# A change to a kernel

A Trainium2 kernel in Tile for eight cores. Each change is traced through the code before it is run; then its result is given, and at the end why.

## The inputs

From the reference program:

~~~python
D_MODEL = 1024
BATCH = 1
SEQ = 256
DEPTH = 2
EPS = 1e-6
ROPE_THETA = 10000.0
BLOCK = 128
MLA_HEADS = 4
MLA_Q_RANK = 256
MLA_KV_RANK = 128
MLA_NOPE = 128
MLA_ROPE = 64
MLA_V = 128
MLA_QK = MLA_NOPE + MLA_ROPE
MLA_WIDTH = MLA_HEADS * MLA_V
SWA_HEADS = 8
SWA_KV_HEADS = 2
SWA_HEAD_DIM = 64
WINDOW = 128
SWA_WIDTH = SWA_HEADS * SWA_HEAD_DIM
MIX_WIDTH = MLA_WIDTH + SWA_WIDTH
IN_SPLITS = (MLA_Q_RANK, MLA_KV_RANK, MLA_ROPE,
             SWA_HEADS * SWA_HEAD_DIM, SWA_KV_HEADS * SWA_HEAD_DIM, SWA_KV_HEADS * SWA_HEAD_DIM)
IN_COLS = sum(IN_SPLITS)
D_FF = 2816
kernel_name = "hybrid_mla_swa_sink_macaron"
_drawn_inputs = setup_float32
def setup_float32(seed: int = 0) -> dict:
    key = jax.random.key(0)
    ks = iter(jax.random.split(key, 32))
    def w(shape, fan_in):
        return jax.random.normal(next(ks), shape, jnp.float32) * (fan_in ** -0.5)
    def gain(shape):
        return 1.0 + 0.02 * jax.random.normal(next(ks), shape, jnp.float32)
    L = DEPTH
    return {
        "x": jax.random.normal(next(ks), (BATCH, SEQ, D_MODEL), jnp.float32),
        "ffn1_norm": gain((L, D_MODEL)),
        "ffn1_w_gate": w((L, D_MODEL, D_FF), D_MODEL),
        "ffn1_w_up": w((L, D_MODEL, D_FF), D_MODEL),
        "ffn1_w_down": w((L, D_FF, D_MODEL), D_FF),
        "mix_norm": gain((L, D_MODEL)),
        "w_in": w((L, D_MODEL, IN_COLS), D_MODEL),
        "mla_q_a_norm": gain((L, MLA_Q_RANK)),
        "mla_w_q_b": w((L, MLA_Q_RANK, MLA_HEADS * MLA_QK), MLA_Q_RANK),
        "mla_kv_a_norm": gain((L, MLA_KV_RANK)),
        "mla_w_kv_b": w((L, MLA_KV_RANK, MLA_HEADS * (MLA_NOPE + MLA_V)), MLA_KV_RANK),
        "mla_q_norm": gain((L, MLA_QK)),
        "mla_k_norm": gain((L, MLA_QK)),
        "swa_q_norm": gain((L, SWA_HEAD_DIM)),
        "swa_k_norm": gain((L, SWA_HEAD_DIM)),
        "swa_sinks": 0.5 * jax.random.normal(next(ks), (L, SWA_HEADS), jnp.float32),
        "mla_out_norm": gain((L, MLA_WIDTH)),
        "swa_out_norm": gain((L, SWA_WIDTH)),
        "w_o": w((L, MIX_WIDTH, D_MODEL), MIX_WIDTH),
        "ffn2_norm": gain((L, D_MODEL)),
        "ffn2_w_gate": w((L, D_MODEL, D_FF), D_MODEL),
        "ffn2_w_up": w((L, D_MODEL, D_FF), D_MODEL),
        "ffn2_w_down": w((L, D_FF, D_MODEL), D_FF),
    }
def setup_float32(seed=0):
    import zlib
    import numpy as np
    out = dict(_drawn_inputs(seed))
    spreads = {}
    factors = {'ffn1_norm': 4.358,
     'mla_q_a_norm': 6.119,
     'mla_kv_a_norm': 3.104,
     'mla_q_norm': 6.181,
     'mla_k_norm': 6.209,
     'swa_q_norm': 6.41,
     'swa_k_norm': 6.016,
     'swa_sinks': 30.481,
     'mla_out_norm': 11.49,
     'swa_out_norm': 11.419,
     'ffn2_norm': 7.879}
    for name, (base, spread) in spreads.items():
        noise = np.random.default_rng([zlib.crc32(name.encode()), seed]).standard_normal(out[name].shape)
        drawn = base * np.exp(spread * noise) if base else spread * noise
        out[name] = __import__('jax').numpy.asarray(drawn.astype(out[name].dtype))
    for name, factor in factors.items():
        out[name] = (out[name] * factor).astype(out[name].dtype)
    return out
def setup_inputs():
    return {k: jnp.asarray(v).astype(jnp.bfloat16) for k, v in setup_float32(0).items()}
~~~

## The kernel

This version passes the check below. Lines that stand in the diff are not repeated here, as marked.

~~~python
import numpy as np
import ml_dtypes
from concourse import mybir
import concourse.bass as bass
BF = mybir.dt.bfloat16
F16 = mybir.dt.float16
F32 = mybir.dt.float32
ALU = mybir.AluOpType
ACTF = mybir.ActivationFunctionType
AXX = mybir.AxisListType.X
CORES = ("core_a", "core_b", "hbm")
EPS = 1e-6
FT = (128, 128, 96)
def input_shard_spec():
    return {
        "ffn1_w_gate": (None, None, CORES),
        "ffn1_w_up": (None, None, CORES),
        "ffn1_w_down": (None, CORES, None),
        "ffn2_w_gate": (None, None, CORES),
        "ffn2_w_up": (None, None, CORES),
        "ffn2_w_down": (None, CORES, None),
        "mla_w_q_b": (None, None, ("core_a", "core_b")),
        "mla_w_kv_b": (None, None, ("core_a", "core_b")),
        "swa_sinks": (None, CORES),
    }
def _consts():
    p = np.arange(128)
    ident = np.eye(128, dtype=np.float32)
    neg = np.float32(-1e30)
    prev = np.where(p[None, :] > p[:, None], 0.0, neg)
    diag = np.where(p[None, :] <= p[:, None], 0.0, neg)
    fold = np.zeros((128, 128), np.float32)
    for i in range(64):
        for a in (i, i + 64):
            for b in (i, i + 64):
                fold[a, b] = 1.0
    blk = np.zeros((128, 128), np.float32)
    blk[:64, :64] = 1.0
    blk[64:, 64:] = 1.0
    cb = np.concatenate([ident, prev, diag, fold, blk], 1).astype(ml_dtypes.bfloat16)
    pos = np.arange(256, dtype=np.float32)
    inv = (1.0 / (np.float32(10000.0) ** (np.arange(0, 64, 2, dtype=np.float32) / 64))).astype(np.float32)
    ang = (pos[:, None] * inv[None, :]).astype(np.float32)
    cos, sin = np.cos(ang).T, np.sin(ang).T
    trig = np.concatenate([cos, cos, -sin, sin], 0).astype(np.float32)
    return cb, np.ascontiguousarray(trig)
def kernel(tc, ins, outs):
    nc = tc.nc
    out = outs[0]
    V, S, T, G = nc.vector, nc.scalar, nc.tensor, nc.gpsimd
    cb_np, trig_np = _consts()
    cb_d = nc.inline_tensor(cb_np, name="cst_bf")
    trig_d = nc.inline_tensor(trig_np, name="cst_trig")
    pid = nc.sync.partition_id()
    S.preload_act_table_set("natural_log_exp_and_others")
    with (
        tc.sbuf_pool(name="w", bufs=1) as wp,
        tc.sbuf_pool(name="wk", bufs=2) as wk,
        tc.psum_pool(name="pa", bufs=4) as pa,
# ... lines 60 to 106 stand in the diff
            nc.sync.dma_start(out=t[0:96, 2, :], in_=src[256:352, :])
# ... lines 108 to 124 stand in the diff
            G.tensor_copy(q[:, :, 224:256], q[:, :, 128:160])
            if l == 0:
                q32 = wp.tile([128, 2, 256], F32, name="WQB32")
                G.tensor_copy(q32[:], q[:])
                q = q32
            WQB[l] = q
            kv = wp.tile([128, 192], BF, name=f"WKV{l}")
            nc.sync.dma_start(out=kv[:, 0:128], in_=ins["mla_w_kv_b"][l][:, 0:128])
            nc.sync.dma_start(out=kv[:, 128:192], in_=ins["mla_w_kv_b"][l][:, bass.ds((pid % 2) * 64 + 128, 64)])
            if l == 0:
                kv32 = wp.tile([128, 192], F32, name="WKV32")
# ... lines 136 to 153 stand in the diff
                V.memset(t[:], val)
            else:
                V.tensor_copy(t[:], src)
            return t[:]
        ones = const("ones", BF, 1.0)
        ones16 = const("ones16", F16, 1.0)
        halves16 = const("halves16", F16, 0.5)
        ident16 = const("ident16", F16, src=ident)
        blk16 = const("blk16", F16, src=blkm)
        fold = {0: const("fold32", F32, src=foldm), 1: const("fold16", F16, src=foldm)}
        epst = wp.tile([128, 1], F32, name="epst")
        V.memset(epst[:], EPS)
        def rsq(o, i, scale=1.0, bias=None):
            if bias is None:
                S.activation(o, i, ACTF.Ln, scale=scale)
            else:
                S.activation(o, i, ACTF.Ln, scale=scale, bias=bias)
# ... lines 171 to 190 stand in the diff
            S.activation(sq[:], tp[:], ACTF.Square)
            mp = ps.tile([128, 128], F32, name="mp0", tag="s")
            for dt in range(8):
# ... lines 194 to 231 stand in the diff
        for (l, s) in stages:
            for h in range(2):
                k = (l, s, h)
                RS[k] = wp.tile([128, 8, 16 if s == "mx" else 128], F32 if (l, s) == (0, "f1") else F16, name=f"RS{l}{s}{h}")
                if (l, s) == stages[-1]:
                    AGX[k] = wp.tile([128, 1024], BF, name=f"AGX{l}{s}{h}")
                elif (l, s) == stages[0]:
                    AGX[k] = wp.tile([128, 8, 2, 8, 16], F16, name=f"AGX{l}{s}{h}")
                else:
                    AGX[k] = wp.tile([128, 8, 1, 8, 16], F16, name=f"AGX{l}{s}{h}")
        shared = [t[:] for d in (RS, AGX) for t in d.values()]
        with tc.collective(replica_groups=[list(range(8))], shared_outs=shared, sems=24) as cc:
            sems = iter(cc.sems)
            def a2a(dst, src):
                sem = next(sems)
                cc.remote_dma_broadcast_einops(dst, src, remote_sem=sem, rearrange="R p S f -> S p R f")
                cc.wait_inc(sem, 16, acquire=[dst])
            def ag(dst, src, pat="R p f -> S p R f"):
                sem = next(sems)
                cc.remote_dma_broadcast_einops(dst, src, remote_sem=sem, repeat=pat)
                cc.wait_inc(sem, 16, acquire=[dst])
            def ffn_up(l, w, h, xins, rB):
                g = pa.tile([128, 384], F32, name="g", tag="a")
                u = pa.tile([128, 384], F32, name="u", tag="a")
                for dst, W in ((g, WG[l, w]), (u, WU[l, w])):
                    for t in range(3):
                        for dt in range(8):
                            xs = xins(dt)
                            for j, xx in enumerate(xs):
                                T.matmul(dst[:, 128 * t:128 * t + 128], W[:, dt, 128 * t:128 * t + 128], xx,
                                         start=(dt == 0 and j == 0), stop=(dt == 7 and j == len(xs) - 1))
# ... lines 263 to 289 stand in the diff
                Y = wk.tile([128, 8, 8, 16], F32 if first else F16, name="Y1" if first else "Y", tag="big" if first else "Y", bufs=1 if first else 2)
                for half in range(2):
                    d = pd.tile([128, 4, 128], F32, name="d", tag="d")
                    for j in range(4):
                        dt = 4 * half + j
                        for t in range(3):
                            P = FT[t]
                            for q, a in enumerate(aa):
                                T.matmul(d[:, j, :], WD[l, w][0:P, t, 128 * dt:128 * dt + 128], a[0:P, 128 * t:128 * t + 128],
                                         start=(t == 0 and q == 0), stop=(t == 2 and q == len(aa) - 1))
                    ov = Y[:, :, 4 * half:4 * half + 4, :].rearrange("p s d j -> p d s j")
                    iv = d[:].rearrange("p d (s j) -> p d s j", j=16)
                    if half == 0:
                        S.activation(ov, iv, ACTF.Copy)
                    else:
                        V.tensor_copy(ov, iv)
                a2a(RS[l, f"f{w}", h][:], Y[:].rearrange("p s d j -> p s (d j)"))
            def ffn_sum(l, w, h):
                r = RS[l, f"f{w}", h]
                if (l, w) == (0, 1):
                    p = wk.tile([128, 128], F32, name="psum1", bufs=1)
                    V.tensor_reduce(p[:], r[:].rearrange("p r f -> p f r"), AXX, ALU.add)
                    return p
                p = ps.tile([128, 128], F32, name="sum", tag="s")
                for R in range(8):
                    T.matmul(p[:], ident16, r[:, R, :], start=(R == 0), stop=(R == 7))
                return p
            def resid(k, p, c, gcol):
                l, s, h = k
                pv = p[:].rearrange("p (d j) -> p d j", j=16)
                xn = wk.tile([128, 8, 16], F32, name=f"xn{h}")
                V.scalar_tensor_tensor(xn[:], pv, c, X[h][:], ALU.mult, ALU.add)
                X[h] = xn
                if gcol is None:
                    xs = wk.tile([128, 8, 16], BF, name="xs")
                    V.tensor_copy(xs[:], xn[:])
                    tp = pa.tile([16, 8, 128], BF, name="tpo", tag="a")
                    for dt in range(8):
                        T.transpose(tp[:, dt, :], xs[:, dt, :], ident)
                    ob = wk.tile([16, 8, 128], BF, name="ob", tag="Y")
                    S.activation(ob[:, 0:4, :], tp[:, 0:4, :], ACTF.Copy)
                    V.tensor_copy(ob[:, 4:8, :], tp[:, 4:8, :])
                    ag(AGX[k][:], ob[:].rearrange("p a n -> p (a n)"), "R j f -> S (R j) f")
                    nc.sync.dma_start(out=out[0, 128 * h:128 * h + 128, :], in_=AGX[k][:])
                    return
                sq = wk.tile([128, 8, 16], BF, name="sq")
                S.activation(sq[:], xn[:], ACTF.Square)
                xg = wk.tile([128, 8, 16], F32, name="xg")
                V.tensor_tensor(xg[:], xn[:], bc(gc[:, gcol:gcol + 8], 16), ALU.mult)
                mp = ps.tile([128, 16], F32, name="mp", tag="s")
                for dt in range(8):
                    T.matmul(mp[:], ones, sq[:, dt, :], start=(dt == 0), stop=(dt == 7))
                r = wk.tile([128, 16], F32, name="r")
                rsq(r[:], mp[:], 1.0 / 1024, epst[:])
                rb = r[:].unsqueeze(1).to_broadcast([128, 8, 16])
                if (l, s) == (0, "f1"):
                    V.tensor_tensor(xg[:], xg[:], rb, ALU.mult)
                    hs = wk.tile([128, 2, 8, 16], F16, name="hs2")
                    V.tensor_copy(hs[:, 0], xg[:])
                    V.tensor_tensor(hs[:, 1], xg[:], hs[:, 0], ALU.subtract)
                    ag(AGX[k][:].rearrange("p r q d j -> p r (q d j)"), hs[:].rearrange("p q d j -> p (q d j)"))
                else:
                    hs = wk.tile([128, 8, 16], F16, name="hs")
                    V.tensor_tensor(hs[:], xg[:], rb, ALU.mult)
                    ag(AGX[k][:].rearrange("p r q d j -> p r (q d j)"), hs[:].rearrange("p d j -> p (d j)"))
            KN, KR, KS, VM, VS = {}, {}, {}, {}, {}
            for l in range(2):
                D = F32 if l == 0 else F16
                KN[l] = wp.tile([128, 256], D, name=f"KN{l}")
                KR[l] = wp.tile([128, 256], D, name=f"KR{l}")
                KS[l] = wp.tile([128, 256], D, name=f"KS{l}")
                for h in range(2):
                    VM[l, h] = wp.tile([128, 64], F16, name=f"VM{l}{h}")
                    VS[l, h] = wp.tile([128, 64], F16, name=f"VS{l}{h}")
            def mix_attn(l, h):
                D = F32 if l == 0 else F16
                sx = str(l)
                xg = AGX[l, "f1", h]
                nx = 2 if l == 0 else 1
                W = WIN[l]
                hs = slice(128 * h, 128 * h + 128)
                def proj(dst, o):
                    for dt in range(8):
                        for q in range(nx):
                            T.matmul(dst, W[:, dt, o:o + 128], xg[:, :, q, dt, :], start=(dt == 0 and q == 0), stop=(dt == 7 and q == nx - 1))
                a1 = pa.tile([128, 384], F32, name="a1p", tag="a")
                for i, o in ((0, 448), (1, 576), (2, 704)):
                    proj(a1[:, 128 * i:128 * i + 128], o)
                a0 = pa.tile([128, 512], F32, name="a0", tag="a")
                for i, o in ((2, 256), (0, 0), (1, 128), (3, 384)):
                    proj(a0[:, 128 * i:128 * i + 128], o)
                sqs = wk.tile([128, 384], F16, name="sqs")
                S.activation(sqs[:], a1[:], ACTF.Square, scale=SQ)
                rp = wk.tile([128, 384], D, name="rp" + sx, tag="rp")
                V.tensor_tensor(rp[:], a1[:], TR[l][:, h].rearrange("p a n -> p (a n)"), ALU.mult)
                s1 = ps.tile([128, 256], F32, name="s1", tag="s")
                T.matmul(s1[:], halves16, sqs[:, 0:256], start=True, stop=True)
                rqk = wk.tile([128, 256], F32, name="rqk")
                rsq(rqk[:], s1[:], SS / 64, epst[:])
                sqc = wk.tile([128, 384], F16, name="sqc")
                S.activation(sqc[:], a0[:, 0:384], ACTF.Square, scale=SQ)
                cq = wk.tile([128, 2, 128], D, name="cq" + sx, tag="cq")
                for i in range(2):
                    S.activation(cq[:, i, :], a0[:, 128 * i:128 * i + 128], ACTF.Copy, scale=gc[:, 48 + 2 * l + i:49 + 2 * l + i])
                s2 = ps.tile([128, 256], F32, name="s2", tag="s")
                T.matmul(s2[:, 128:256], ones16, sqc[:, 256:384], start=True, stop=True)
                for i in range(2):
                    T.matmul(s2[:, 0:128], ones16, sqc[:, 128 * i:128 * i + 128], start=(i == 0), stop=(i == 1))
                ru = wk.tile([128, 128], F32, name="ru")
                rsq(ru[:], s2[:, 128:256], SS / 128, epst[:])
                ckv = wk.tile([128, 128], D, name="ckv" + sx, tag="ckv")
                V.scalar_tensor_tensor(ckv[:], a0[:, 256:384], gc[:, 52 + l:53 + l], ru[:], ALU.mult, ALU.mult)
                tq = wk.tile([128, 128], F32, name="tq")
                V.tensor_scalar(tq[:], s2[:, 0:128], EPS / 256, EPS * EPS / SS, ALU.mult, ALU.add)
                vt = wk.tile([64, 128], F16, name="vt")
                V.tensor_copy(vt[:], a0[0:64, 384:512])
# ... lines 406 to 413 stand in the diff
                        T.matmul(b0[:, 128 * i:128 * i + 128], WQB[l][:, k, 128 * i:128 * i + 128], cq[:, k, :], start=(k == 0), stop=(k == 1))
                T.matmul(b0[:, 256:384], WKV[l][:, 0:128], ckv[:], start=True, stop=True)
                T.matmul(b0[:, 384:448], ckv[:], WKV[l][:, 128:192], start=True, stop=True)
                sq2 = wk.tile([128, 384], F16, name="sq2")
                S.activation(sq2[:], b0[:, 0:384], ACTF.Square, scale=SQ)
                S.activation(VM[l, h][:], b0[:, 384:448], ACTF.Copy)
                s3 = ps.tile([128, 256], F32, name="s3", tag="s")
                T.matmul(s3[:, 0:128], ones16, sq2[:, 0:128], start=True, stop=False)
                T.matmul(s3[:, 0:128], halves16, sq2[:, 128:256], start=False, stop=True)
                T.matmul(s3[:, 128:256], ones16, sq2[:, 256:384], start=True, stop=False)
                T.matmul(s3[:, 128:256], halves16, sqs[:, 256:384], start=False, stop=True)
                qsw = wk.tile([128, 128], D, name="qsw" + sx, tag="qsw")
                V.tensor_tensor(qsw[:], rp[:, 0:128], rqk[:, 0:128], ALU.mult)
                V.tensor_tensor(KS[l][:, hs], fo[:, 0:128], rqk[:, 128:256], ALU.mult)
                qt = wk.tile([128, 2, 128], F32, name="qt")
                V.tensor_tensor(qt[:].rearrange("p a n -> p (a n)"), b0[:, 0:256], TQ[l][:, h].rearrange("p a n -> p (a n)"), ALU.mult)
                rq_ = wk.tile([128, 128], F32, name="rq_")
                V.scalar_tensor_tensor(rq_[:], s3[:, 0:128], 1.0 / 192, tq[:], ALU.mult, ALU.add)
                rsq(rq_[:], rq_[:], SS)
                qf = wk.tile([128, 2, 128], D, name="qf" + sx, tag="qf")
                V.tensor_tensor(qf[:], qt[:], rq_[:].unsqueeze(1).to_broadcast([128, 2, 128]), ALU.mult)
                rk = wk.tile([128, 128], F32, name="rk")
# ... lines 436 to 441 stand in the diff
                T.matmul(sc[:, 1, 0:nk], ident, maskp[:, 256 - nk:256], start=False, stop=True)
                T.matmul(sc[:, 0, 0:nk], qf[:, 0, :], KN[l][:, 0:nk], start=True, stop=False)
                T.matmul(sc[:, 0, 0:nk], qf[:, 1, :], KR[l][:, 0:nk], start=False, stop=False)
                T.matmul(sc[:, 0, nk - 128:nk], ident, maskp[:, 128:256], start=False, stop=True)
                nm = wk.tile([128, 2], F32, name="nm")
                V.tensor_reduce(nm[:], sc[:, :, 0:nk], AXX, ALU.max, negate=True)
                V.tensor_tensor(nm[:, 1:2], nm[:, 1:2], nsink[:, l:l + 1], ALU.min)
                p = wk.tile([128, 2, 256], F16, name="p")
                sm = wk.tile([128, 3], F32, name="sm")
                S.activation(p[:, 0, 0:nk], sc[:, 0, 0:nk], ACTF.Exp, bias=nm[:, 0:1], accum_out=sm[:, 0:1])
                S.activation(p[:, 1, 0:nk], sc[:, 1, 0:nk], ACTF.Exp, bias=nm[:, 1:2], accum_out=sm[:, 1:2])
                S.activation(sm[:, 2:3], sink[:, l:l + 1], ACTF.Exp, bias=nm[:, 1:2])
                V.tensor_tensor(sm[:, 1:2], sm[:, 1:2], sm[:, 2:3], ALU.add)
                rs = wk.tile([128, 2], F32, name="rs")
# ... lines 456 to 461 stand in the diff
                        T.transpose(pt[:, i, kb, :], p[:, i, 128 * kb:128 * kb + 128], ident16)
                pT = wk.tile([128, 2, 2, 128], F16, name="pT")
                S.activation(pT[:, 0, 0:h + 1], pt[:, 0, 0:h + 1], ACTF.Copy)
                V.tensor_copy(pT[:, 1, 0:h + 1], pt[:, 1, 0:h + 1])
                av = ps.tile([128, 128], F32, name="av", tag="s")
                for i, VV in ((0, VM), (1, VS)):
                    for kb in range(h + 1):
                        T.matmul(av[64 * i:64 * i + 64, :], VV[l, kb][:], pT[:, i, kb, :], start=(kb == 0), stop=(kb == h))
# ... lines 470 to 475 stand in the diff
                S.activation(sq[:], r[:], ACTF.Square, scale=SQ)
                og = wk.tile([128, 8, 16], F32, name="og", tag="xg")
                V.tensor_tensor(og[:], r[:], bc(gout[:, 8 * l:8 * l + 8], 16), ALU.mult)
                so = ps.tile([128, 16], F32, name="so", tag="s")
                for R in range(8):
                    T.matmul(so[:], blk16, sq[:, R, :], start=(R == 0), stop=(R == 7))
                ro = wk.tile([128, 16], F32, name="ro")
                rsq(ro[:], so[:], SS / 512, epst[:])
                mixed = wk.tile([128, 8, 16], F16, name="mixed")
                V.tensor_tensor(mixed[:], og[:], ro[:].unsqueeze(1).to_broadcast([128, 8, 16]), ALU.mult)
                po = pd.tile([128, 128], F32, name="po", tag="d")
                for dt in range(8):
                    for R in range(8):
                        T.matmul(po[:, 16 * dt:16 * dt + 16], WO[l][:, R, 128 * dt:128 * dt + 128], mixed[:, R, :], start=(R == 0), stop=(R == 7))
                return po
            def ffn_in(l, w, h):
                if (l, w) == (0, 1):
# ... lines 493 to 516 stand in the diff
~~~

## The check

Each version is built for the chip and then run in the instruction-level simulator with its race detector on. The run must end, and the outputs must be finite and agree with the reference within bounds. A version can fail by a data race, a semaphore race, a deadlock, NaN or inf, wrong values, a read of memory that it has not written, or a refusal by the build. The simulator fills memory that was never written with NaN and refuses most reads of bytes that still belong to an earlier tile. Tile gives a tile its slot at its first write; tiles of one tag take their slots in the order in which the code first writes them, while other ready work may be reordered; a deadlock over slots is found when the kernel is built. The race detector takes semaphore waits and drains, with what follows from them, as order. Queue order serves between TensorE's matmuls and transposes, except in the row-tile case below; on another engine it does not order a compute instruction's write after an earlier compute instruction's read, whatever the distance. It also counts as data races, when nothing orders them, two engines on one PSUM bank and 32-partition quadrant, reads included; two matmuls from different row tiles of one tiling mode into one bank and quadrant; and two Pool instructions in which different Q7 cores both read or both write the same 16 partitions, the cores being counted from each operand's start partition. A wait on an engine's compute instruction covers its earlier compute instructions. Most reads of SBUF or PSUM bytes last written under another tensor's name are refused, padding included.

## Change 1, to the kernel above

~~~diff
--- before.py
+++ after.py
@@ -60,47 +60,48 @@
         tc.psum_pool(name="pd", bufs=2) as pd,
         tc.psum_pool(name="ps", bufs=2) as ps,
     ):
-        xt = []
-        for b in range(2):
-            t = wp.tile([128, 1024], BF, name=f"xt{b}")
-            nc.sync.dma_start(out=t[:], in_=ins["x"][0, 128 * b:128 * b + 128, :])
-            xt.append(t)
-        cb = wp.tile([128, 640], BF, name="cb")
-        nc.scalar.dma_start(out=cb[:], in_=cb_d[:, :])
-        ident, maskp, foldm, blkm = cb[:, 0:128], cb[:, 128:384], cb[:, 384:512], cb[:, 512:640]
         NR = 72
         rows = wp.tile([NR, 128], BF, name="rows")
         V.memset(rows[:], 0.0)
-        rq = nc.scalar
-        def ld(r, n, ap, c0=0, c1=128):
-            rq.dma_start(out=rows[r:r + n, c0:c1], in_=ap)
-        ld(0, 16, ins["ffn1_norm"][:, :].rearrange("l (a p) -> (l a) p", p=128))
-        ld(16, 16, ins["mix_norm"][:, :].rearrange("l (a p) -> (l a) p", p=128))
-        ld(32, 16, ins["ffn2_norm"][:, :].rearrange("l (a p) -> (l a) p", p=128))
-        ld(48, 4, ins["mla_q_a_norm"][:, :].rearrange("l (a p) -> (l a) p", p=128))
-        ld(52, 2, ins["mla_kv_a_norm"][:, :])
-        ld(54, 2, ins["mla_q_norm"][:, 0:128])
-        ld(56, 2, ins["mla_k_norm"][:, 0:128])
-        for r0, nm, o in ((58, "mla_q_norm", 128), (60, "mla_k_norm", 128), (62, "swa_q_norm", 0), (64, "swa_k_norm", 0)):
-            ld(r0, 2, ins[nm][:, o:o + 64], 0, 64)
-            ld(r0, 2, ins[nm][:, o + 32:o + 64], 64, 96)
-            ld(r0, 2, ins[nm][:, o:o + 32], 96, 128)
+        xt = [wp.tile([128, 1024], BF, name=f"xt{b}") for b in range(2)]
+        cb = wp.tile([128, 640], BF, name="cb")
+        nc.sync.dma_start(out=xt[0][:], in_=ins["x"][0, 0:128, :])
+        nc.scalar.dma_start(out=cb[:], in_=cb_d[:, :])
+        rows0 = wp.tile([8, 128], BF, name="rows0")
+        nc.scalar.dma_start(out=rows0[:], in_=ins["ffn1_norm"][0].rearrange("(a p) -> a p", p=128))
+        ident, maskp, foldm, blkm = cb[:, 0:128], cb[:, 128:384], cb[:, 384:512], cb[:, 512:640]
         rows2 = wp.tile([16, 128], BF, name="rows2")
-        rq.dma_start(out=rows2[:, 0:64], in_=ins["mla_out_norm"][:, :].rearrange("l (a p) -> (l a) p", p=64))
-        rq.dma_start(out=rows2[:, 64:128], in_=ins["swa_out_norm"][:, :].rearrange("l (a p) -> (l a) p", p=64))
         sk = wp.tile([1, 2], BF, name="sk")
-        rq.dma_start(out=sk[:], in_=ins["swa_sinks"][:, :].rearrange("l o -> o l"))
         trig = wp.tile([128, 256], F32, name="trig")
-        rq.dma_start(out=trig[:], in_=trig_d[:, :])
+        def load_rows():
+            def ld(r, n, ap, c0=0, c1=128):
+                nc.sync.dma_start(out=rows[r:r + n, c0:c1], in_=ap)
+            ld(0, 16, ins["ffn1_norm"][:, :].rearrange("l (a p) -> (l a) p", p=128))
+            ld(16, 16, ins["mix_norm"][:, :].rearrange("l (a p) -> (l a) p", p=128))
+            ld(32, 16, ins["ffn2_norm"][:, :].rearrange("l (a p) -> (l a) p", p=128))
+            ld(48, 4, ins["mla_q_a_norm"][:, :].rearrange("l (a p) -> (l a) p", p=128))
+            ld(52, 2, ins["mla_kv_a_norm"][:, :])
+            ld(54, 2, ins["mla_q_norm"][:, 0:128])
+            ld(56, 2, ins["mla_k_norm"][:, 0:128])
+            for r0, nm, o in ((64, "mla_q_norm", 128), (66, "mla_k_norm", 128), (68, "swa_q_norm", 0), (70, "swa_k_norm", 0)):
+                ld(r0, 2, ins[nm][:, o:o + 64], 0, 64)
+            V.tensor_copy(rows[64:72, 64:96], rows[64:72, 32:64])
+            V.tensor_copy(rows[64:72, 96:128], rows[64:72, 0:32])
+            nc.sync.dma_start(out=trig[:], in_=trig_d[:, :])
+            nc.sync.dma_start(out=rows2[:, 0:64], in_=ins["mla_out_norm"][:, :].rearrange("l (a p) -> (l a) p", p=64))
+            nc.sync.dma_start(out=rows2[:, 64:128], in_=ins["swa_out_norm"][:, :].rearrange("l (a p) -> (l a) p", p=64))
+            nc.sync.dma_start(out=sk[:], in_=ins["swa_sinks"][:, :].rearrange("l o -> o l"))
         xo = wp.tile([32, 1024], BF, name="xo")
         WG, WU, WD = {}, {}, {}
-        def load_ffn(l, w):
+        def load_ffn(l, w, first=False):
             nm = f"ffn{w}"
             for D, k in ((WG, "gate"), (WU, "up")):
                 t = wp.tile([128, 8, 384], BF, name=f"W{k}{l}{w}", tag=f"W{k}", bufs=2)
                 G.memset(t[:, :, 352:384], 0.0)
                 nc.sync.dma_start(out=t[:, :, 0:352], in_=ins[f"{nm}_w_{k}"][l].rearrange("(a p) f -> p a f", p=128))
                 D[l, w] = t
+                if first and k == "gate":
+                    nc.sync.dma_start(out=xt[1][:], in_=ins["x"][0, 128:256, :])
             t = wp.tile([128, 3, 1024], BF, name=f"Wd{l}{w}", tag="Wd", bufs=2)
             src = ins[f"{nm}_w_down"][l]
             nc.sync.dma_start(out=t[:, 0:2, :], in_=src[0:256, :].rearrange("(a p) d -> p a d", p=128))
@@ -108,17 +109,6 @@
             WD[l, w] = t
         WIN, WQB, WKV, WO = {}, {}, {}, {}
         def load_mix(l):
-            w = wp.tile([128, 8, 832], BF, name=f"WIN{l}", tag="WIN")
-            src = ins["w_in"][l].rearrange("(a p) f -> p a f", p=128)
-            nc.sync.dma_start(out=w[:, :, 0:384], in_=src[:, :, 0:384])
-            nc.sync.dma_start(out=w[:, :, 704:768], in_=src[:, :, 384:448])
-            nc.sync.dma_start(out=w[:, :, 448:512], in_=src[:, :, bass.ds(pid * 64 + 448, 64)])
-            nc.sync.dma_start(out=w[:, :, 576:640], in_=src[:, :, bass.ds((pid // 4) * 64 + 960, 64)])
-            nc.sync.dma_start(out=w[:, :, 384:448], in_=src[:, :, bass.ds((pid // 4) * 64 + 1088, 64)])
-            for o in (448, 576, 704):
-                G.tensor_copy(w[:, :, o + 64:o + 96], w[:, :, o + 32:o + 64])
-                G.tensor_copy(w[:, :, o + 96:o + 128], w[:, :, o:o + 32])
-            WIN[l] = w
             q = wp.tile([128, 2, 256], BF, name=f"WQB{l}")
             nc.sync.dma_start(out=q[:, :, 0:192], in_=ins["mla_w_q_b"][l].rearrange("(a p) f -> p a f", p=128))
             G.tensor_copy(q[:, :, 192:224], q[:, :, 160:192])
@@ -136,18 +126,27 @@
                 G.tensor_copy(kv32[:], kv[:])
                 kv = kv32
             WKV[l] = kv
+            w = wp.tile([128, 8, 832], BF, name=f"WIN{l}", tag="WIN")
+            src = ins["w_in"][l].rearrange("(a p) f -> p a f", p=128)
+            nc.sync.dma_start(out=w[:, :, 0:384], in_=src[:, :, 0:384])
+            nc.sync.dma_start(out=w[:, :, 704:768], in_=src[:, :, 384:448])
+            nc.sync.dma_start(out=w[:, :, 448:512], in_=src[:, :, bass.ds(pid * 64 + 448, 64)])
+            nc.sync.dma_start(out=w[:, :, 576:640], in_=src[:, :, bass.ds((pid // 4) * 64 + 960, 64)])
+            nc.sync.dma_start(out=w[:, :, 384:448], in_=src[:, :, bass.ds((pid // 4) * 64 + 1088, 64)])
+            for o in (448, 576, 704):
+                G.tensor_copy(w[:, :, o + 64:o + 96], w[:, :, o + 32:o + 64])
+                G.tensor_copy(w[:, :, o + 96:o + 128], w[:, :, o:o + 32])
+            WIN[l] = w
             o = wp.tile([128, 8, 1024], BF, name=f"WO{l}", tag="WO")
             nc.sync.dma_start(out=o[0:64], in_=ins["w_o"][l][0:512, :].rearrange("(r p) d -> p r d", p=64))
             nc.sync.dma_start(out=o[64:128], in_=ins["w_o"][l][512:1024, :].rearrange("(r p) d -> p r d", p=64))
             WO[l] = o
-        load_ffn(0, 1)
+        load_ffn(0, 1, True)
+        load_rows()
         for h in range(2):
             nc.sync.dma_start(out=xo[16 * h:16 * h + 16, :], in_=ins["x"][0, bass.ds(pid * 16 + 128 * h, 16), :])
         load_mix(0)
         load_ffn(0, 2)
-        load_ffn(1, 1)
-        load_mix(1)
-        load_ffn(1, 2)
         def const(nm, dt, val=None, src=None):
             t = wp.tile([128, 128], dt, name=nm)
             if src is None:
@@ -171,20 +170,20 @@
             S.activation(o, o, ACTF.Exp, scale=-0.5)
         SQ = 1.0 / 16
         SS = 256.0
-        gps = ps.tile([128, NR], BF, name="gps", tag="s")
-        T.transpose(gps[:], rows[:], ident[0:NR, 0:NR])
-        gc = wp.tile([128, NR], F32, name="gc")
-        V.tensor_copy(gc[:], gps[:])
+        g0ps = ps.tile([128, 8], BF, name="g0ps", tag="s")
+        T.transpose(g0ps[:], rows0[:], ident[0:8, 0:8])
+        gc0 = wp.tile([128, 8], F32, name="gc0")
+        V.tensor_copy(gc0[:], g0ps[:])
         def bc(ap, n):
             return ap.unsqueeze(2).to_broadcast([128, ap.shape[1], n])
-        XT, R0 = [], []
-        for b in range(2):
+        XT, R0 = {}, {}
+        def prelude(b):
             tp = pa.tile([128, 8, 128], BF, name="tp", tag="a")
             for dt in range(8):
                 T.transpose(tp[:, dt, :], xt[b][:, 128 * dt:128 * dt + 128], ident)
             X0 = wp.tile([128, 2, 8, 128], BF, name=f"XT{b}")
             xg0 = wk.tile([128, 8, 128], F32, name="xg0", tag="big", bufs=1)
-            V.tensor_tensor(xg0[:], tp[:], bc(gc[:, 0:8], 128), ALU.mult)
+            V.tensor_tensor(xg0[:], tp[:], bc(gc0[:], 128), ALU.mult)
             S.activation(X0[:, 0], xg0[:], ACTF.Copy)
             V.tensor_tensor(X0[:, 1], xg0[:], X0[:, 0], ALU.subtract)
             sq = wk.tile([128, 8, 128], BF, name="sq0", tag="Y")
@@ -194,38 +193,43 @@
                 T.matmul(mp[:], ones, sq[:, dt, :], start=(dt == 0), stop=(dt == 7))
             r0 = wp.tile([128, 128], F32, name=f"r0_{b}")
             rsq(r0[:], mp[:], 1.0 / 1024, epst[:])
-            XT.append(X0)
-            R0.append(r0)
+            XT[b] = X0
+            R0[b] = r0
         X = {}
-        xop = ps.tile([128, 8, 32], BF, name="xop", tag="s")
-        for dt in range(8):
-            T.transpose(xop[:, dt, :], xo[:, 128 * dt:128 * dt + 128], ident[0:32, 0:32])
-        for h in range(2):
-            X[h] = wp.tile([128, 8, 16], F32, name=f"X0_{h}")
-            V.tensor_copy(X[h][:], xop[:, :, 16 * h:16 * h + 16])
-        g2ps = ps.tile([128, 16], BF, name="g2ps", tag="s")
-        T.transpose(g2ps[:], rows2[:], ident[0:16, 0:16])
+        gc = wp.tile([128, NR], F32, name="gc")
         gout = wp.tile([128, 16], F32, name="gout")
-        V.tensor_copy(gout[:], g2ps[:])
-        skp = ps.tile([128, 2], F32, name="skp", tag="s")
-        T.matmul(skp[:], ones[0:1, :], sk[:], start=True, stop=True)
         sink = wp.tile([128, 2], F32, name="sink")
-        V.tensor_copy(sink[:], skp[:])
         nsink = wp.tile([128, 2], F32, name="nsink")
-        V.tensor_scalar(nsink[:], sink[:], -1.0, None, ALU.mult)
         gqk = wp.tile([128, 2], F32, name="gqk")
-        V.scalar_tensor_tensor(gqk[:], gc[:, 54:56], 192.0 ** -0.5, gc[:, 56:58], ALU.mult, ALU.mult)
+        def prelude2():
+            gps = ps.tile([128, NR], BF, name="gps", tag="s")
+            T.transpose(gps[:], rows[:], ident[0:NR, 0:NR])
+            V.tensor_copy(gc[:], gps[:])
+            xop = ps.tile([128, 8, 32], BF, name="xop", tag="s")
+            for dt in range(8):
+                T.transpose(xop[:, dt, :], xo[:, 128 * dt:128 * dt + 128], ident[0:32, 0:32])
+            for h in range(2):
+                X[h] = wp.tile([128, 8, 16], F32, name=f"X0_{h}")
+                V.tensor_copy(X[h][:], xop[:, :, 16 * h:16 * h + 16])
+            g2ps = ps.tile([128, 16], BF, name="g2ps", tag="s")
+            T.transpose(g2ps[:], rows2[:], ident[0:16, 0:16])
+            V.tensor_copy(gout[:], g2ps[:])
+            skp = ps.tile([128, 2], F32, name="skp", tag="s")
+            T.matmul(skp[:], ones[0:1, :], sk[:], start=True, stop=True)
+            V.tensor_copy(sink[:], skp[:])
+            V.tensor_scalar(nsink[:], sink[:], -1.0, None, ALU.mult)
+            V.scalar_tensor_tensor(gqk[:], gc[:, 54:56], 192.0 ** -0.5, gc[:, 56:58], ALU.mult, ALU.mult)
         TR, TQ = {}, {}
         def tables(l):
             tr = wp.tile([128, 2, 3, 128], F32, name=f"TR{l}", tag="TR")
             tq = wp.tile([128, 2, 2, 128], F32, name=f"TQ{l}", tag="TQ")
             for h in range(2):
                 tg = trig[:, 128 * h:128 * h + 128]
-                V.tensor_scalar(tr[:, h, 0, :], tg, gc[:, 62 + l:63 + l], 0.125, ALU.mult, ALU.mult)
-                V.tensor_scalar(tr[:, h, 1, :], tg, gc[:, 64 + l:65 + l], None, ALU.mult)
-                V.tensor_scalar(tr[:, h, 2, :], tg, gc[:, 60 + l:61 + l], None, ALU.mult)
+                V.tensor_scalar(tr[:, h, 0, :], tg, gc[:, 68 + l:69 + l], 0.125, ALU.mult, ALU.mult)
+                V.tensor_scalar(tr[:, h, 1, :], tg, gc[:, 70 + l:71 + l], None, ALU.mult)
+                V.tensor_scalar(tr[:, h, 2, :], tg, gc[:, 66 + l:67 + l], None, ALU.mult)
                 V.tensor_copy(tq[:, h, 0, :], gqk[:, l:l + 1].to_broadcast([128, 128]))
-                V.tensor_scalar(tq[:, h, 1, :], tg, gc[:, 58 + l:59 + l], 192.0 ** -0.5, ALU.mult, ALU.mult)
+                V.tensor_scalar(tq[:, h, 1, :], tg, gc[:, 64 + l:65 + l], 192.0 ** -0.5, ALU.mult, ALU.mult)
             TR[l], TQ[l] = tr, tq
         stages = [(l, s) for l in range(2) for s in ("f1", "mx", "f2")]
         RS, AGX = {}, {}
@@ -263,27 +267,27 @@
                 r3 = None if rB is None else rB.unsqueeze(1).to_broadcast([128, 3, 128])
                 def v3(t):
                     return t[:].rearrange("p (t n) -> p t n", t=3)
+                gs = wk.tile([128, 384], F32, name="gs")
+                th = wk.tile([128, 384], F32, name="th")
                 if rB is not None:
-                    gs = wk.tile([128, 384], F32, name="gs", bufs=1)
                     V.tensor_tensor(v3(gs), v3(g), r3, ALU.mult)
+                    S.activation(th[:], gs[:], ACTF.Exp, scale=-1.0)
                 else:
-                    gs = g
-                th = wk.tile([128, 384], F32, name="th")
-                S.activation(th[:], gs[:], ACTF.Exp, scale=-1.0)
+                    S.activation(th[:], g[:], ACTF.Exp, scale=-1.0)
+                    V.tensor_scalar(gs[:], g[:], 1.0 / 16, None, ALU.mult)
                 V.tensor_scalar(th[:], th[:], 1e18, None, ALU.min)
                 S.activation(th[:], th[:], ACTF.Ln, bias=1.0)
                 S.activation(th[:], th[:], ACTF.Exp, scale=-1.0)
+                V.tensor_tensor(gs[:], gs[:], u[:], ALU.mult)
                 if rB is not None:
+                    V.tensor_tensor(v3(gs), v3(gs), r3, ALU.mult)
                     V.tensor_tensor(gs[:], gs[:], th[:], ALU.mult)
-                    V.tensor_tensor(v3(gs), v3(gs), r3, ALU.mult)
-                    V.tensor_tensor(gs[:], gs[:], u[:], ALU.mult)
-                    a = [wk.tile([128, 384], BF, name=f"ahl{j}", bufs=2) for j in range(2)]
+                    a = [wk.tile([128, 384], BF, name=f"ahl{j}") for j in range(2)]
                     S.activation(a[0][:], gs[:], ACTF.Copy)
                     V.tensor_tensor(a[1][:], gs[:], a[0][:], ALU.subtract)
                     return a
-                V.scalar_tensor_tensor(th[:], gs[:], 1.0 / 16, th[:], ALU.mult, ALU.mult)
                 a = wk.tile([128, 384], F16, name="a")
-                V.tensor_tensor(a[:], th[:], u[:], ALU.mult)
+                V.tensor_tensor(a[:], gs[:], th[:], ALU.mult)
                 return [a]
             def ffn_down(l, w, h, aa):
                 first = (l, w) == (0, 1)
@@ -406,8 +410,9 @@
                 vtp = ps.tile([128, 64], F16, name="vtp", tag="s")
                 T.transpose(vtp[:], vt[:], ident16[0:64, 0:64])
                 V.tensor_copy(VS[l, h][:], vtp[:])
-                fo = ps.tile([128, 256], F32, name="fo", tag="s")
+                fo = pd.tile([128, 256], F32, name="fo", tag="d")
                 T.matmul(fo[:], fold[l], rp[:, 128:384], start=True, stop=True)
+                yield (3.7 * nx, 2.0)
                 b0 = pa.tile([128, 448], F32, name="b0", tag="a")
                 for i in range(2):
                     for k in range(2):
@@ -436,6 +441,7 @@
                 rsq(rk[:], s3[:, 128:256], SS / 192, epst[:])
                 V.tensor_tensor(KN[l][:, hs], b0[:, 256:384], rk[:], ALU.mult)
                 V.tensor_tensor(KR[l][:, hs], fo[:, 128:256], rk[:], ALU.mult)
+                yield (1.5, 2.8)
                 nk = 128 * (h + 1)
                 sc = pa.tile([128, 2, 256], F32, name="sc", tag="a")
                 T.matmul(sc[:, 1, 0:nk], qsw[:], KS[l][:, 0:nk], start=True, stop=False)
@@ -456,6 +462,7 @@
                 V.reciprocal(rs[:], sm[:, 0:2])
                 for i in range(2):
                     V.tensor_scalar(p[:, i, 0:nk], p[:, i, 0:nk], rs[:, i:i + 1], None, ALU.mult)
+                yield (0.6, 2.8)
                 pt = ps.tile([128, 2, 2, 128], F16, name="pt", tag="s")
                 for i in range(2):
                     for kb in range(h + 1):
@@ -470,6 +477,7 @@
                 o = wk.tile([128, 8, 16], F16, name="o")
                 S.activation(o[:].rearrange("p r j -> p (r j)"), av[:], ACTF.Copy)
                 a2a(RS[l, "mx", h][:], o[:])
+                yield (0.8, 3.2)
             def mix_out(l, h):
                 r = RS[l, "mx", h]
                 sq = wk.tile([128, 8, 16], F16, name="sqo")
@@ -493,24 +501,49 @@
                     return (lambda dt: [XT[h][:, 0, dt, :], XT[h][:, 1, dt, :]]), R0[h][:]
                 t = AGX[(l, "mx", h) if w == 2 else (l - 1, "f2", h)]
                 return (lambda dt: [t[:, :, 0, dt, :]]), None
-            for l in range(2):
-                for h in range(2):
+            def chain(h):
+                prelude(h)
+                yield (1.0, 3.0)
+                for l in range(2):
                     xin, rB = ffn_in(l, 1, h)
                     a = ffn_up(l, 1, h, xin, rB)
+                    if l == 0 and h == 1:
+                        prelude2()
+                    yield (6.4, 3.5) if l == 0 else (3.2, 2.0)
+                    if l == 0 and h == 1:
+                        tables(0)
                     ffn_down(l, 1, h, a)
-                tables(l)
-                for h in range(2):
+                    if (l, h) == (0, 1):
+                        load_ffn(1, 1)
+                    yield (3.2, 4.0) if l == 0 else (1.6, 3.3)
                     p = ffn_sum(l, 1, h)
                     resid((l, "f1", h), p, 0.5 if l == 0 else 8.0, 16 + 8 * l)
-                for h in range(2):
-                    mix_attn(l, h)
-                for h in range(2):
+                    yield (0.2, 6.0) if l == 0 else (0.9, 4.0)
+                    yield from mix_attn(l, h)
                     p = mix_out(l, h)
                     resid((l, "mx", h), p, 1.0, 32 + 8 * l)
-                for h in range(2):
+                    if (l, h) == (0, 1):
+                        load_mix(1)
+                        tables(1)
+                    yield (2.6, 4.5)
                     xin, rB = ffn_in(l, 2, h)
                     a = ffn_up(l, 2, h, xin, rB)
+                    yield (3.2, 2.0)
                     ffn_down(l, 2, h, a)
-                for h in range(2):
+                    if (l, h) == (0, 1):
+                        load_ffn(1, 2)
+                    yield (1.6, 3.3)
                     p = ffn_sum(l, 2, h)
                     resid((l, "f2", h), p, 8.0, 8 if l == 0 else None)
+                    yield (0.9, 4.0)
+            gens, ready, pe = [chain(0), chain(1)], [0.0, 0.5], 0.0
+            live = [True, True]
+            while any(live):
+                h = min((i for i in range(2) if live[i]), key=lambda i: ready[i])
+                try:
+                    c = next(gens[h])
+                except StopIteration:
+                    live[h] = False
+                    continue
+                pe = max(pe, ready[h]) + c[0]
+                ready[h] = pe + c[1]
~~~

### Trace

1. The hunks, in order.
 - (a) Loads: `xt` allocated together; new `rows0` [8,128]; `load_rows` on sync; RoPE gain rows moved from 58–65 to 64–71, their last 64 columns made by two Vector copies.
 - (b) `load_ffn` gains `first`, which places xt[1]'s DMA after the gate weights. `load_mix` issues WQB and WKV before WIN.
 - (c) The layer-1 loads leave the start.
 - (d) `g0ps`/`gc0` [128,8]; `prelude(b)` and `prelude2` become functions; `tables` uses columns 64–71.
 - (e) `ffn_up`: `gs` in SBUF on both paths, 2 buffers; product order changed.
 - (f) `fo` moves from `ps` tag "s" to `pd` tag "d"; `mix_attn` yields.
 - (g) The driver becomes two generators interleaved by a cost estimate.

2. Gain rows. `ld(r0, 2, ins[nm][:, o:o + 64], 0, 64)` fills columns 0:64 of rows 64–71. Then `rows[64:72, 64:96]` takes 32:64 and `rows[64:72, 96:128]` takes 0:32. The old DMAs put o+32:o+64 in 64:96 and o:o+32 in 96:128, so the contents agree. Start partition 64 is shared by input and output, and the two copies touch disjoint destinations. Rows 58–63 are zero from `V.memset(rows[:], 0.0)`, so the transpose reads no unwritten bytes. Consumers: swa_q 62→68, swa_k 64→70, mla_k 60→66, mla_q 58→64. The `tables` lines use 68, 70, 66 and 64; `gqk` still uses 54:58. All match.

3. gc0. `rows0` has 8 partitions of 128, wholly written by one DMA. `T.transpose(g0ps[:], rows0[:], ident[0:8, 0:8])` gives [128,8] bf16 in PSUM. The Trainium skill's PSUM page says a 2-byte transpose writes slots in pairs; 8 is even with unit step, so every element lands at its address. `bc(gc0[:], 128)` equals the former `gc[:, 0:8]`, since rows 0–7 are ffn1_norm of layer 0.

4. Does any chain read `X[h]` or `gc` before `prelude2` is coded? Driver by hand, ready = [0, 0.5]:
 - h0 prelude: pe 1, ready0 4. h1 prelude: pe 2, ready1 5.
 - h0 ffn_up: pe 10.4, ready0 13.9. h1 ffn_up plus `prelude2`: pe 16.8, ready1 20.3.
 - h0 ffn_down: pe 20.0, ready0 24.0. h1 at 20.3: `tables(0)`, ffn_down, `load_ffn(1, 1)`; pe 23.5, ready1 27.5.
 - h0 at 24.0: `resid`, the first reader of `X[0]` and `gc`. It follows `prelude2`, and `TR[0]` exists before `mix_attn`.
 No KeyError and no early read.

5. Later trips. h0 resid ready 30.2, h1 33.7; h0 attention part 1 pe 37.6, ready 39.6; h1 part 1 pe 45, ready 47. Part 2: h0 ready 49.3, h1 51.3. Part 3: 52.7, 54.7. Part 4: 56.7, 58.7. Then mix_out h0 at 56.7 (ready 63.8), h1 at 58.7 (ready 66.4). ffn_up 63.8 and 66.4; ffn_down 69 and 72.2; resid 75.1 and 77.1; layer 1 starts 80 and 82. Its part 1 starts at 96.2 and 98.2, part 2 at 101.9 and 105.6. The chains alternate throughout, so h1's scores over `KN[l][:, 0:nk]` with nk=256 follow h0's write of columns 0:128.

6. Weights sharing a slot. `load_mix(1)` (WIN, WO with one buffer) and `tables(1)` are coded after h1's mix_out at 58.7; h0's mix_out is at 56.7, so every layer-0 reader of WIN, WO, TR and TQ stands earlier. `load_ffn(1, 1)` is the third gate/up/down set in two buffers, coded after both ffn_down(0,1) calls. `load_ffn(1, 2)` comes after ffn_down(0,2,1) at 72.2, h0's being at 69. No slot cycle here.

7. PSUM slots across yields. `fo` is the only PSUM tile held over one: written in part 1, last read by the KR line in part 2. Order on tag "d": fo0, fo1, then po0, po1 after part 4. Two are live in two buffers. On "s", s1 is freed by `rqk`, s2 by `tq` before the next part; in `prelude2` gps, xop, g2ps and skp each have their reader before the second-next allocation. On "a", a1/a0, b0, sc and g/u begin and end within a segment. Four plus two plus two banks make the eight.

8. SBUF tiles across yields: rp, rqk, sqs, cq, ckv and tq (part 1→2), qsw and qf (2→3), p (3→4), ahl0/ahl1 and a (up→down). Each has one live tile per chain in two buffers, and the next allocation comes after h0's release. `xn{h}` is per chain. Coded order is therefore itself a feasible order for slots.

9. `ffn_up`. Without rB: exp(-g) into th, then gs = g/16, times u, times th; formerly g/16·sigmoid·u. Same product in fp32. Both ScalarE and VectorE read g's bank; Tile serialises same-bank accesses by two engines. With rB: g·r·u·r·th, same factors. Each Vector instruction has at most one PSUM input. `V.tensor_scalar(th[:], th[:], 1e18, None, ALU.min)` still caps before Ln.

10. Semaphores. Twelve a2a and twelve ag calls take the 24 of `sems=24`; the coded order is identical on every core, since the driver uses constants only. Each `a2a`/`ag` keeps its own `wait_inc(sem, 16, ...)`.

11. Space, bytes per partition. wp: loads 9248, FFN weights 36864, WQB/WKV 5632, WIN/WO 29696, constants 2080, gains 480, XT/r0/X0 10240, TR/TQ 5120, RS 21504, AGX 28672, K/V 5632: 155168. wk with 2 buffers: about 53696, with gs at 3072. Sum 208864 against about 208 KiB. It grew by 1536 + 288 and leaves about 4 KiB. It fits on this sum, though any hidden builder reserve is not visible.

12. Moved Pool work: the copies in `load_mix` all start at partition 0, so each Q7 core meets only its own 16 partitions. xt[1]'s DMA precedes its transposes in code, and `cb` is loaded before `const` reads it.

13. Weighing: no fault followed through. The riskiest new access is h0's `resid` reading `X[0]` and `gc`, closed by the `prelude2()` call in h1's ffn_up segment at 5, ahead of h0's 24.0; next is `fo` over a yield, closed by pd's two buffers. The remaining risk is the narrow SBUF margin. The forecast is a pass.

Verdict before the run: it passes the check (chance of passing: 83 in 100).

### Result

The version passed the check.

## Why change 1 passed

A near version deadlocked:

~~~text
concourse.bass_interp.DeadlockException: Deadlock detected!
Tile Wgate12_1590 (needed by I-1591, InstMemset from kernel.py::100) is waiting for a slot of tag 'Wgate' of pool 'w' (bufs=2); all of that tag's slots are held by Wgate02_180, Wgate11_681.
Tile Wup12_1593 (needed by I-1594, InstMemset from kernel.py::100) is waiting for a slot of tag 'Wup' of pool 'w' (bufs=2); all of that tag's slots are held by Wup02_183, Wup11_684.
Tile WO1_1393 (needed by I-1394, InstDMACopy from kernel.py::141) is waiting for a slot of tag 'WO' of pool 'w' (bufs=1); all of that tag's slots are held by WO0_177.
[cut]
~~~

From that version to this one:

~~~diff
--- before.py
+++ after.py
@@ -411,5 +411,5 @@
                 T.transpose(vtp[:], vt[:], ident16[0:64, 0:64])
                 V.tensor_copy(VS[l, h][:], vtp[:])
-                fo = ps.tile([128, 256], F32, name="fo", tag="s")
+                fo = pd.tile([128, 256], F32, name="fo", tag="d")
                 T.matmul(fo[:], fold[l], rp[:, 128:384], start=True, stop=True)
                 yield (3.7 * nx, 2.0)
~~~

The coded order frees every slot in time, and the build accepts it. The place where that could most easily break is `fo`, the one PSUM tile held over a `yield`. It is written in `mix_attn`'s first part and last read by `V.tensor_tensor(KR[l][:, hs], fo[:, 128:256], rk[:], ALU.mult)` in the second.

The driver runs h0's first part at 30.2, h1's at 33.7 and h0's second at 39.6, so both `fo` tiles are live together. In `pd`, tag "d", they fill the two buffers; the next "d" tile, `po`, is coded after both KR lines.

In the near version the two `fo` tiles fill both "s" slots of `ps`. h0's `s3` needs a slot for its first write while neither is free; `rk` is computed from `s3`, and KR, the release of h0's `fo`, needs `rk`. That is a cycle.

The printed message names only the stalled `Wgate12`, `Wup12` and `WO1`. These are downstream: the tiles that hold their slots have their last readers in layer 0's `mix_out` and in `ffn_up` calls after it, which wait for `mix_attn`; the "s" entry is not in the printed part. The two versions differ only in the `fo` line. The rule, from the check's text, is that a tile takes its slot at its first write and tiles of a tag take slots in coded order.

The kernel before the change also had `fo` in "s", but `mix_attn(l, h)` ran whole for one h, leaving the other slot for `s3`.

On a chip. No chip run of this version is shown, and a pass in the simulator leaves that open.

The trace in hindsight. The forecast was right. Step 7 decided it: it found that `fo` alone crosses a yield among the PSUM tiles, and that "s" tiles such as `s1`, `s2` and those of `prelude2` are freed in time; it did not try `fo` in "s".

Step 4 is false in "the first reader of `X[0]` and `gc`": `gc` is read earlier, by the `gqk` line in `prelude2` and by `tables(0)` at 20.3. Step 13 ranks that access above `fo`, but `fo` is where the near version broke.

The driver times and the byte sums (155168, 53696, 208864) recount. The pass settles the doubt in step 11 about space: the build accepted it.

To carry over. When straight-line code is cut into interleaved generators, list each pool tile live across a yield, and count per tag how many are live at once when the next tile of that tag, needed to free them, is first written.
